# A change to a kernel

A Trainium2 kernel in raw Bass. Each change is traced through the code before it is run; then its result is given, and at the end why.

## The inputs

From the reference program:

~~~python
D_MODEL = 1024
BATCH = 1
SEQ = 512
DEPTH = 2
DEC_BATCH = 8
DEC_SEQ = 4
PAST_LEN = 1024
PAGE_SIZE = 128
N_ATTN_LAYERS = (DEPTH + 1) // 2
N_CONV_LAYERS = DEPTH // 2
A_WIDTH = D_MODEL // 2
HD_A = 64
H_A = A_WIDTH // (2 * HD_A)
DK_A = 2 * HD_A
DV_A = 2 * HD_A
B_WIDTH = D_MODEL - A_WIDTH
CONV_B_WIDTH = 31
C_WIDTH = D_MODEL
CONV_C_WIDTH = 3
IN_EVEN = 3 * A_WIDTH + 2 * B_WIDTH
N_GROUPS = 4
EXPERTS_PER_GROUP = 8
N_EXPERTS = N_GROUPS * EXPERTS_PER_GROUP
TOP_K_IN_GROUP = 2
F_EXPERT = 512
MOE_BLOCK = 128
Q_BLOCK = 128
ALIBI_MAX = 8.0
EPS = 1e-6
NEG_BIG = -1e30
kernel_name = 'hybrid_diffattn_conformer_shortconv_hmoe_step'
~~~

The reference program's inputs, by name, type and shape:

~~~text
x_prompt: float32 [1, 512, 1024]
x_sample: float32 [8, 4, 1024]
cache_k: float32 [1, 80, 128, 4, 128]
cache_v: float32 [1, 80, 128, 4, 128]
state_conv_b: float32 [1, 8, 30, 512]
state_conv_c: float32 [1, 8, 2, 1024]
page_table: int32 [8, 8]
c_prompt: float32 [1, 1024]
c_sample: float32 [8, 1024]
norm_mix_g: float32 [2, 1024]
norm_ffn_g: float32 [2, 1024]
w_ada: float32 [2, 1024, 6144]
b_ada: float32 [2, 6144]
w_in_a: float32 [1, 1024, 2560]
q_norm_g: float32 [1, 2, 64]
k_norm_g: float32 [1, 2, 64]
lam_q1: float32 [1, 64]
lam_k1: float32 [1, 64]
lam_q2: float32 [1, 64]
lam_k2: float32 [1, 64]
subln_g: float32 [1, 128]
convb_w: float32 [1, 31, 1, 512]
convb_b: float32 [1, 512]
convb_ln_g: float32 [1, 512]
convb_ln_b: float32 [1, 512]
w_out_a: float32 [1, 1024, 1024]
w_in_c: float32 [1, 1024, 3072]
convc_w: float32 [1, 3, 1, 1024]
w_out_c: float32 [1, 1024, 1024]
w_group: float32 [2, 1024, 4]
b_group: float32 [2, 4]
w_router: float32 [2, 1024, 32]
b_router: float32 [2, 32]
w_gate_up: float32 [2, 32, 1024, 1024]
w_down: float32 [2, 32, 512, 1024]
~~~

## The kernel

This version passes the check below. Parts that the changes do not touch are left out, as marked.

~~~python
from contextlib import ExitStack
import numpy as np
import concourse.bass as bass
from concourse import mybir
F32 = mybir.dt.float32
I32 = mybir.dt.int32
ALU = mybir.AluOpType
ACT = mybir.ActivationFunctionType
AX = mybir.AxisListType.X
P = 128
D = 1024
KD = D // P
TP, NSEQ, TS = 512, 8, 4
NS = NSEQ * TS
T = TP + NS
NT = TP // P + 1
LS = NT - 1
H, HD = 4, 64
PAST, PAGE = 1024, 128
NPG = PAST // PAGE
BW = 31
PAD = BW - 1
# ... lines 23 to 38 left out
C_ID, C_ONE, C_UP, C_I32, C_I32M, C_GRPM, C_I32N, C_ROW, C_FAR, C_PASS, C_EPS, C_SUM, NC = (
# ... lines 40 to 67 left out
def sample_bias():
# ... lines 69 to 77 left out
    to = np.arange(64)
# ... lines 79 to 81 left out
W_U, W_US, W_CV, W_V, W_RAW, W_SG = 0, 2168, 3256, 5432, 7992, 9528
W_N = W_SG + T
W_PT, W_E = W_RAW, W_CV
W_QB, W_S, W_KT, W_PS, W_OS, W_CM = 1216, 2240, 3296, 7992, 8568, 9592
# ... lines 86 to 92 left out
W_XG2, W_XT2, W_HH2, W_HT2, W_Y2, W_G2 = 6144, 7168, 7680, 7936, 8192, 8704
W_ROW = 2048
W_G, W_YB, W_SC, W_GS = 0, 1024, 2048, 8192
W_RA, W_RB = 9760, 8448
assert W_RA + KD * NS <= W_N and W_RB + KD * NS <= W_G2 and R_EX + 6 * 48 <= W_BP and W_G2 + D <= W_RA
def hybrid_step(nc, a, o):
    with ExitStack() as ctx:
# ... lines 100 to 106 left out
        hT = sb("hT", [P, KD, T])
        W = sb("W", [P, W_N])
        C = sb("C", [P, NC])
# ... lines 110 to 123 left out
        ps = ctx.enter_context(nc.psum_tensor("ps", [P, 8, 512], F32))
# ... lines 125 to 139 left out
        def bank(b, *dims, rows=P, at=0):
            v = ps[0:rows, b, at:at + int(np.prod(dims))]
            if len(dims) == 1:
                return v
            n = "abcd"[:len(dims)]
            return v.rearrange(f"p ({' '.join(n)}) -> p {' '.join(n)}", **dict(zip(n, dims)))
        uT, uS = w(W_U, 4, PAD + TP), w(W_US, 4, NSEQ, PAD + TS)
        cv, V, raw, sg = w(W_CV, 4, T), w(W_V, NT, 512), w(W_RAW, 3, 512), w(W_SG, T)
        hflat = Hb[:, :, :].rearrange("p a b -> p (a b)")
        QT = hflat[:, 0:H * T].rearrange("p (h t) -> p h t", h=H)
        KT = hflat[:, H * T:2 * H * T].rearrange("p (h t) -> p h t", h=H)
        sq = hflat[:, 2 * H * T:2 * H * T + 512]
        zT = hflat[:, 0:KD * T].rearrange("p (c t) -> p c t", c=KD)
        vS, vK, vN = w(W_VS, KD, NSEQ, 2 + TS), w(W_VK, KD, 2), w(W_VN, KD, NS)
        xg, xT = w(W_XG, 2, D), w(W_XT, 2, KD, P)
        hh, hhT, yh = w(W_HH, 2, 256), w(W_HT, 2, 2, P), w(W_Y, 2, 512)
        xg2, xT2 = w(W_XG2, D, rows=XC), w(W_XT2, KD, XC)
        hh2, hhT2, yh2 = w(W_HH2, P), w(W_HT2, 4, XC), w(W_Y2, 256)
        tflat = hT[:, :, :].rearrange("p c t -> p (c t)")
        def y_pair(i, k):
            at = 2 * i + k
            r = P if i < LS else NS
            if i < 2:
                return hflat[0:r, D * at:D * at + D]
            if i < LS:
                return W[0:r, D * (at - 4):D * (at - 4) + D]
            return tflat[0:r, D * (1 + k):D * (2 + k)]
        def store_rows(eng, at, y, done_sem, parts=2):
# ... lines 168 to 173 stand in the diff
            return slice(P * i, P * i + rows(i))
        def mod(l, m):
            return modT[:, MODS * KD * l + KD * m:MODS * KD * l + KD * m + KD, :]
        slot_in = [sem(f"slot_in{s}") for s in range(NSLOT)]
        v_in = [sem(f"v_in{j}") for j in range(2)]
# ... lines 179 to 185 stand in the diff
            "sp_q sp_kt sp_eva sp_evd sp_s sp_new sp_d sp_exp sp_pt sp_ptev sp_ov sp_oev sp_ot sp_h "
            "on_sq on_mm on_root on_ok ln_mm ln_x ln_sq ln_root ln_n out_dma "
            "bch_mm cg_ok z_ok vs_in vs_tr vs_ok vo_tr vo_ok dve carried rows_set pad_set c_in misc_in route_in").split()}
        per_layer = dict(rms1_sum=NT, rms1_root=1, rms1_inv=1, rms2_sum=NT, rms2_root=NT, xn_a=2, xn_d=3, tr1=KD + 1,
                         ev1a=4, ev1d=5, gate_mm=1, gate_ev=4, wo_mm=2 * NT, wo_mul=2 * NT, wo_add=2 * NT, bc_mm=1,
                         bc_ev=8, rep_ok=4, h_ok=NT, disp=32 * NT, tr2=2 * LS + 1, ev2a=2 * LS + 1, lg_mm=1,
                         r_dif=1, r_exp=1, r_ok=1, cnt_mm=1, idx_ok=1, bounds=1, gate2_mm=1,
                         gate2_ev=4, y_w1=NT, y_mul=NT, y_add=NT)
        L = {n: sem(n) for n in per_layer}
        def layer_wait(eng, l, name, n):
            eng.wait_ge(L[name], per_layer[name] * l + n)
        M = {n: sem("m_" + n) for n in "xt_mm xa_ok xd_ok g0_mm gu_mm silu_ok h_ok ht_mm ht_ok down_mm y_ok".split()}
        x_in, y_out = ([sem(f"{n}{j}") for j in range(2)] for n in ("x_rows_in", "y_rows_out"))
# ... lines 199 to 212 left out
            def link(ins):
                n[0] += 1
                ins.then_inc(S[name], 1)
                eng.wait_ge(S[name], n[0])
# ... lines 217 to 253 left out
        def _(sp):
            def load(s, src):
                sp.dma_start(ring[:, s, :].rearrange("p (k n) -> p k n", k=KD), src).then_inc(slot_in[s], 16)
# ... lines 257 to 269 left out
            for l in range(2):
                for dst, src in ((rb[:, l, 0:G], a["b_group"][l:l + 1, :].to_broadcast([P, G])),
# ... lines 272 to 274 left out
                    sp.dma_start(dst, src).then_inc(S["route_in"], 16)
            sp.wait_ge(S["page_in"], 16)
            ck = a["cache_k"][0].rearrange("n r h d -> n r (h d)")
            cvd = a["cache_v"][0].rearrange("n r h d -> n r (h d)")
            def cache(s, n, src):
                for g in range(NPG):
                    page = sp.value_load(pgt[0:1, n * NPG + g:n * NPG + g + 1], min_val=0, max_val=a["cache_k"].shape[1] - 1)
                    sp.dma_start(ring[:, s, 512 * g:512 * g + 512], src[page, :, :]).then_inc(slot_in[s], 16)
# ... lines 283 to 293 left out
            def experts(l):
                gu = a["w_gate_up"][l].rearrange("e (k p) n -> e p k n", p=P)
                dn = a["w_down"][l].rearrange("e (k p) n -> e p k n", p=P)
                def part(e, j, k):
                    src = gu[e, :, 4 * k:4 * k + 4, :] if k < 2 else dn[e, :, :, :]
                    sp.dma_start(ring[:, 3 * j + k, :].rearrange("p (k n) -> p k n", k=4), src).then_inc(
                        slot_in[3 * j + k], 16)
                for s in range(NSLOT):
                    if l == 0 and s < 4:
                        sp.wait_ge(S["sp_ov"], (6, 7, 5, 8)[s])
                    elif l == 0:
                        layer_wait(sp, 0, "wo_mm", NT if s == 5 else 2 * NT)
                    elif s < 2:
                        layer_wait(sp, 1, "wo_mm", NT * (s + 1))
# ... lines 308 to 310 left out
                def rows_in(p, j):
                    sp.wait_ge(M["xt_mm"], pdone(l, p - 2))
                    sp.dma_start(xg[:, j, :], x_dram[bass.ds(P * p, P), :]).then_inc(x_in[j], 16)
# ... lines 314 to 351 left out
        def _(pe):
            mm, tr = nc.tensor.matmul, nc.tensor.transpose
            def tile8(s):
                return ring[:, s, :].rearrange("p (k n) -> p k n", k=KD)
# ... lines 356 to 361 left out
            pe.wait_ge(S["c_ev"], 1)
            for c in range(KD):
                x = tr(ps[:, 7, 9 * c:9 * c + 9], W[0:9, W_C + P * c:W_C + P * c + P], ident[0:9, 0:9])
            x.then_inc(S["c_tr"], 1)
            pe.wait_ge(S["c_ev"], 2)
            pe.wait_ge(S["pad_set"], 2)
            def row_turns(it, s):
                n = NSLOT * it + s
                pe.wait_ge(S["row_ok"], n + 1)
                pe.wait_ge(S["ada_ev"], n + 1)
                carry(pe)
                for m in range(4):
                    x = mm(ps[:, 2 + s % 2, 9 * m:9 * m + 9], w(W_ROW, 2, 4, P)[:, s % 2, m, :], C[:, C_SUM:C_SUM + 9],
                           start=True, stop=True)
                x.then_inc(S["row_tr"], 1)
            pe.sem_inc(S["row_tr"], 2)
            pe.wait_ge(S["params_in"], 16 * 9)
            tr(ps[:, 6, 0:96], W[0:96, 0:P], ident[0:96, 0:96])
            tr(ps[:, 6, 96:165], W[0:69, P:2 * P], ident[0:69, 0:69])
            tr(ps[:, 6, 165:289], W[0:124, 2 * P:3 * P], ident[0:124, 0:124]).then_inc(S["prm_tr"], 1)
            with pe.Fori(0, 4) as it:
                for s in range(NSLOT):
                    pe.wait_ge(slot_in[s], 16 * it + 16)
                    if s >= 2:
                        pe.wait_ge(S["row_ok"], NSLOT * it + (s - 1))
                    for k in range(KD):
                        z = 32 * (k % 4)
                        x = mm(ps[z:z + 32, s % 2, :], cT[:, k, :], tile8(s)[:, k, :], start=(k < 4), stop=(k >= 4))
                    x.then_inc(slot_free[s], 1)
                    if s >= 1:
# ... lines 392 to 397 stand in the diff
                for c in range(KD):
                    if c >= 4:
                        layer_wait(pe, l, "ev1a" if c % 2 == 0 else "ev1d", (c - 4) // 2 + 1)
                    for i in range(4):
                        x = tr(ps[:, c % 4, P * i:P * i + P], Hb[:, i, P * c:P * c + P], ident)
                    x.then_inc(L["tr1"], 1)
                for c in range(KD):
                    x = tr(ps[:, 4, NS * c:NS * c + NS], Hb[0:NS, LS, P * c:P * c + P], ident[0:NS, 0:NS])
# ... lines 406 to 408 left out
            def spread(l, n, src, b0, at=W_RA):
                for c in range(KD):
                    mm(ps[:, b0 + c // 4, P * (c % 4):P * (c % 4) + P], src[:, c, 0:1].to_broadcast([P, P]), ident,
                       start=True, stop=True)
                layer_wait(pe, l, "rep_ok", n)
                for c in range(KD):
                    x = mm(ps[0:NS, b0 + 2 + c // 4, P * (c % 4):P * (c % 4) + P], w(at, KD, NS)[:, c, :], ident,
                           start=True, stop=True)
                return x
            def h_spreads(l):
                spread(l, 1, scT[:, 2 + l, :, :], 0)
                spread(l, 2, mod(l, 3), 4, W_RB).then_inc(L["bc_mm"], 1)
            def out_proj(l, yT, slots, arrived):
                for n, s in enumerate(slots):
# ... lines 423 to 430 stand in the diff
                        x.then_inc(L["wo_mm"], 1)
            norm_transposes(0)
            pe.wait_ge(slot_in[0], 80)
            pe.wait_ge(slot_in[1], 80)
            for m in range(4):
# ... lines 436 to 447 stand in the diff
                for c in range(4):
                    x = tr(ps[:, 6 + r, 120 * c:120 * c + 120], w(W_RAW + 512 * r, 4, P, rows=120)[:, c, :],
                           ident[0:120, 0:120])
            x.then_inc(S["st_tr"], 1)
            pe.wait_ge(S["st_ev"], 2)
            pe.wait_ge(S["u_ok"], 8)
            for u in range(3 * NT):
# ... lines 455 to 465 stand in the diff
                    r = rows(v % NT)
                    pe.wait_ge(S["tok_g"], v + 1)
                    if v >= 2:
                        pe.wait_ge(S["tok_ev"], v - 1)
                    for c in range(H):
                        x = tr(ps[:, 6 + v % 2, P * c:P * c + r], raw[0:r, v % 3, P * c:P * c + P], ident[0:r, 0:r])
                    x.then_inc(S["tok_tr"], 1)
            meet(pe, 1)
            for c in range(4):
                mm(ps[:, 0, :], ones, cv[:, c, 0:TP], start=(c == 0), stop=(c == 3))
            for c in range(4):
                x = mm(ps[:, 1, 0:NS], ones, cv[:, c, TP:T], start=(c == 0), stop=(c == 3))
            x.then_inc(S["ln_mm"], 1)
            pe.wait_ge(S["un_ok"], 1)
            for c in range(4):
                tr(ps[0:PAD, 6, P * c:P * c + P], uT[:, c, TP:TP + PAD], ident)
# ... lines 482 to 484 left out
            for c in range(4):
                pe.wait_ge(S["ln_sq"], c + 1)
                v = w(W_RAW, 2, T)[:, c % 2, :]
                mm(ps[:, 2, :], ones, v[:, 0:TP], start=(c == 0), stop=(c == 3), skip_group_check=True)
                x = mm(ps[:, 3, 0:NS], ones, v[:, TP:T], start=(c == 0), stop=(c == 3), skip_group_check=True)
# ... lines 490 to 499 left out
            def norm_sums(h):
                pe.wait_ge(S["on_sq"], h + 1)
                mm(ps[:, 6 + h % 2, :], ones, sq, start=True, stop=True).then_inc(S["on_mm"], 1)
# ... lines 503 to 568 left out
            def weights(g):
# ... lines 570 to 576 left out
                mm(ps[0:NS, 2, 64:128], w(W_S, PAST + NS)[:, PAST:PAST + NS], cm, start=True, stop=True).then_inc(
                    S["sp_pt"], 1)
            def values(i):
# ... lines 580 to 594 left out
                mm(ps[0:32, 6 + i % 2, :], pT[0:NS, NPG, at:at + 32], V[0:NS, LS, :], start=False, stop=True,
                   skip_group_check=True).then_inc(S["sp_ov"], 1)
# ... lines 597 to 639 left out
            mm(ps[:, 4, 0:H * NS], ones, sq[:, 0:H * NS], start=True, stop=True).then_inc(S["on_mm"], 1)
# ... lines 641 to 645 left out
            layer_wait(pe, 0, "gate_ev", 4)
            out_proj(0, hT, (5, 4), (80, 96))
            def ffn(l, k0):
                layer_wait(pe, l, "wo_mul", 2 * NT)
                def logits(i):
                    layer_wait(pe, l, "ev2a", min(2 * i + 2, 2 * LS + 1))
# ... lines 652 to 676 left out
                mm(ps[:, 6, 0:E * NT], upper, w(R_CC, E * NT), start=False, stop=True, skip_group_check=True).then_inc(
# ... lines 678 to 698 left out
                def pair_turns(lane, count, p):
                    pe.wait_ge(x_in[lane], count * 16 + (16 * (PAIRS // 2) * l + 16))
# ... lines 701 to 769 left out
            for c in range(KD):
                x = tr(ps[:, 7, 16 * c:16 * c + 16], w(W_ST, D, rows=16)[:, P * c:P * c + P], ident[0:16, 0:16])
            x.then_inc(S["vs_tr"], 1)
            pe.wait_ge(S["vs_ok"], 1)
            for c in range(KD):
                if c >= 2:
                    pe.wait_ge(S["z_ok"], c - 1)
                for s in range(3):
# ... lines 778 to 789 stand in the diff
                tr(ps[0:2, c // 4, P * (c % 4):P * (c % 4) + P], vK[:, c, :], ident)
            for c in range(KD):
                x = tr(ps[0:NS, 2 + c // 4, P * (c % 4):P * (c % 4) + P], vN[:, c, :], ident)
            x.then_inc(S["vo_tr"], 1)
            spread(1, 3, mod(1, 2), 4).then_inc(L["gate_mm"], 1)
            pe.wait_ge(S["vo_ok"], 4)
            out_proj(1, zT, (0, 1), (in1[0], in1[1]))
            ffn(1, 10)
        @block.scalar
        def _(act):
            fn = nc.scalar.activation
            def copy(out, src, **k):
                return fn(out, src, ACT.Copy, **k)
            def ld(dst, src, name="params_in"):
                act.dma_start(dst, src).then_inc(S[name], 16)
# ... lines 805 to 809 left out
            ld(W[0:1, W_C:W_C + D], a["c_prompt"], "c_in")
            ld(W[1:9, W_C:W_C + D], a["c_sample"], "c_in")
            ld(C[:, :], a["consts"], "c_in")
# ... lines 813 to 822 left out
            fn(W[0:9, W_C:W_C + D], W[0:9, W_C:W_C + D], ACT.Silu).then_inc(S["c_ev"], 1)
            act.wait_ge(S["c_tr"], 1)
            copy(cT[:, :, 0:9], bank(7, KD, 9)).then_inc(S["c_ev"], 1)
            act.dma_start(X[:, 0:4, :], a["x_prompt"][0].rearrange("(i p) d -> p i d", p=P)).then_inc(S["x_in"], 16)
            act.dma_start(X[0:NS, LS, :], a["x_sample"].rearrange("s t d -> (s t) d")).then_inc(S["x_in"], 16)
# ... lines 828 to 833 left out
            act.wait_ge(S["lam_sum"], 1)
            fn(lamw[:, 2:4], lamw[:, 0:2], ACT.Exp).then_inc(S["lam_exp"], 1)
            with act.Fori(0, 4) as it:
                for s in range(NSLOT):
                    n = NSLOT * it + s
                    act.wait_ge(slot_free[s], it + 2)
                    act.wait_ge(S["row_tr"], n + 1)
                    copy(w(W_ROW, 2, 512)[:, s % 2, :], ps[:, s % 2, :]).then_inc(S["row_ok"], 1)
            def root(out, src, n):
                return fn(out, src, ACT.Sqrt, scale=1.0 / n, bias=epsc[0:src.shape[0], :])
            def rms(l, r):
                for i in range(NT):
                    fn(Hb[0:rows(i), i, :], X[0:rows(i), i, :], ACT.Square,
                       accum_out=st[0:rows(i), i:i + 1]).then_inc(L[f"rms{r}_sum"], 1)
                layer_wait(act, l, f"rms{r}_sum", NT)
                root(st[:, 8:8 + NT], st[:, 0:NT], D).then_inc(L[f"rms{r}_root"], 1)
            def h_rows(l):
                layer_wait(act, l, "bc_mm", 1)
                for n, at in enumerate((W_AP, W_AS, W_BP, W_BS)):
                    r = NS if n % 2 else P
                    for z in range(2):
                        copy(w(at + 512 * z, 512, rows=r), ps[0:r, 2 * n + z, :]).then_inc(L["bc_ev"], 1)
            def norm(l):
                rms(l, 1)
                layer_wait(act, l, "rms1_inv", 1)
                for i in range(2):
                    fn(Hb[:, i, :], X[:, i, :], ACT.Copy, scale=st[:, 16 + i:17 + i]).then_inc(L["xn_a"], 1)
            def norm_ev(l):
                for c in range(0, KD, 2):
# ... lines 863 to 868 stand in the diff
                    copy(to[:, 512 * z:512 * z + 512], ps[:, b + z, :]).then_inc(L[name + "_ev"], 1)
                    copy(to_s[:, 512 * z:512 * z + 512], ps[0:NS, b + 2 + z, :]).then_inc(L[name + "_ev"], 1)
            act.wait_ge(S["x_in"], 32)
            act.wait_ge(S["pad_set"], 1)
            norm(0)
            meet(act, 0)
            for r in range(2):
# ... lines 876 to 887 stand in the diff
                fn((QT if v < NT else KT)[:, :, toks(i)], bank(6 + v % 2, H, P)[:, :, 0:r], ACT.Copy,
# ... lines 889 to 894 stand in the diff
                if u == 3 * NT - 1:
                    act.wait_ge(S["conv"], conv_done(3, BW))
                if u >= 2 * NT:
                    copy(V[0:r, i, :], ps[0:r, u % 4, :]).then_inc(S["tok_copy"], 1)
                    if u == 2 * NT:
                        tok_ev(u - 1)
                    continue
                if u >= 3:
                    act.wait_ge(S["tok_tr"], u - 2)
                if u - 3 >= NT:
                    act.wait_ge(S["kv_out"], 16 * (u - 3 - NT + 1))
                copy(raw[0:r, u % 3, :], ps[0:r, u % 4, :]).then_inc(S["tok_copy"], 1)
# ... lines 907 to 909 left out
                fn(sq[0:r, :], raw[0:r, u % 3, :], ACT.Square).then_inc(S["tok_sq"], 1)
# ... lines 911 to 918 left out
            copy(so[0:PAD, 0:512], ps[0:PAD, 6, :]).then_inc(S["uo_ev"], 1)
            copy(so[0:NS, 512:1024], ps[0:NS, 7, :]).then_inc(S["uo_ev"], 1)
            for c in range(4):
# ... lines 922 to 924 left out
                fn(w(W_RAW, 2, T)[:, c % 2, :], cv[:, c, :], ACT.Square).then_inc(S["ln_sq"], 1)
            act.wait_ge(S["ln_mm"], 5)
            root(sg[:, 0:TP], ps[:, 2, :], 512).then_inc(S["ln_root"], 1)
            root(sg[:, TP:T], ps[:, 3, 0:NS], 512).then_inc(S["ln_root"], 1)
# ... lines 929 to 932 left out
            act.dma_start(o["conv_b_prompt"][0, 0], so[0:PAD, 0:512]).then_inc(S["out_dma"], 16)
            act.dma_start(o["conv_b_sample"][0, :, 0:PAD - TS, :], a["state_conv_b"][0, :, TS:PAD, :]).then_inc(
                S["out_dma"], 16)
            for s in range(NSEQ):
                act.dma_start(o["conv_b_sample"][0, s, PAD - TS:PAD, :], so[TS * s:TS * s + TS, 512:1024]).then_inc(
                    S["out_dma"], 16)
            meet(act, 2)
            act.dma_start(x_dram.rearrange("(n p) d -> p n d", p=P), X[:, 0:1, :].to_broadcast([P, XR // P, D])).then_inc(
# ... lines 941 to 956 left out
            for u in range(4 * H):
# ... lines 958 to 963 left out
                copy(w(W_PT, 4, TP)[:, 0:i + 1, P * i:P * i + P], bank(4 + u % 2, i + 1, P)).then_inc(S["at_pt"], 1)
                if i == 3:
                    act.wait_ge(S["at_o"], h + 1)
                    copy(hT[:, h, 0:TP], ps[:, 6 + h % 2, :]).then_inc(S["at_ov"], 1)
                    act.wait_ge(S["at_ov"], h + 1)
                    fn(sq, hT[:, h, 0:TP], ACT.Square).then_inc(S["on_sq"], 1)
# ... lines 970 to 975 left out
            def keys(n, qs):
                for q in qs:
# ... lines 978 to 980 left out
                    copy(w(W_KT, 2 * H, 512)[:, q, :], ps[:, 4, :]).then_inc(S["sp_eva"], 1)
            def softmax(g):
                act.wait_ge(S["sp_d"], 5 * g + 4)
                fn(probs, probs, ACT.Exp, bias=st[:, 5:6], accum_out=st[:, 6:7]).then_inc(S["sp_exp"], 1)
            def weights(g):
# ... lines 986 to 988 left out
                copy(w(W_PS, 64 * NPG), ps[:, 3, :]).then_inc(S["sp_ptev"], 1)
                copy(w(W_PS + 64 * NPG, 64, rows=NS), ps[0:NS, 2, 64:128]).then_inc(S["sp_ptev"], 1)
            def values(i):
# ... lines 992 to 994 left out
                copy(w(W_OS, 2, 512)[:, i % 2, :], ps[:, 6 + i % 2, :]).then_inc(S["sp_oev"], 1)
# ... lines 996 to 1002 left out
            for n in range(5, NSEQ):
# ... lines 1004 to 1007 left out
            for i in range(4, NSEQ):
                values(i)
            meet(act, 4)
            fn(sq[:, 0:H * NS].rearrange("p (h t) -> p h t", h=H), hT[:, 0:H, TP:T], ACT.Square).then_inc(S["on_sq"], 1)
            act.wait_ge(S["on_mm"], H + 1)
            root(w(W_RN, H * NS), ps[:, 4, 0:H * NS], 2 * HD).then_inc(S["on_root"], 1)
            h_rows(0)
# ... lines 1015 to 1020 stand in the diff
                    fn(w(W_SC, D, rows=r), X[0:r, i, :], ACT.Square, accum_out=st[0:r, i:i + 1]).then_inc(L["rms2_sum"], 1)
                    layer_wait(act, l, "rms2_sum", i + 1)
                    root(st[0:r, 8 + i:9 + i], st[0:r, i:i + 1], D).then_inc(L["rms2_root"], 1)
                for i in range(LS):
                    for z in range(2):
                        layer_wait(act, l, "tr2", 2 * i + z + 1)
                        copy(hT[:, 4 * z:4 * z + 4, toks(i)], bank(2 * (i % 2) + z, 4, P)).then_inc(L["ev2a"], 1)
                layer_wait(act, l, "tr2", 2 * LS + 1)
                copy(hT[:, :, TP:T], bank(4, KD, NS)).then_inc(L["ev2a"], 1)
                layer_wait(act, l, "r_dif", 1)
                fn(st[:, 56:76], st[:, 56:76], ACT.Exp)
                fn(st[:, 76:81], st[:, 76:81], ACT.Exp).then_inc(L["r_exp"], 1)
                gates(l, "gate2", w(W_G2, D), tflat[0:NS, 0:D], 0)
# ... lines 1034 to 1036 left out
                def pair_turned(lane, count, p):
# ... lines 1038 to 1040 left out
                    copy(flat(xT[:, lane, 0:4, :]), ps[:, 0, :]).then_inc(M["xa_ok"], 1)
                def step(n, j, p, lane, nxt=None):
                    def one_pass(c):
                        act.wait_ge(F["products"], c * 4 + 2)
                        carry(act)
                        fn(hh2, ps[:, 2 + j, 0:P], ACT.Silu).then_inc(F["act"], 1)
# ... lines 1047 to 1053 left out
                    fn(hh[:, j, :], ps[:, 2 + j, 0:256], ACT.Silu).then_inc(M["silu_ok"], 1)
# ... lines 1055 to 1059 left out
                    copy(yh[:, j, :], ps[:, 5 + j, :]).then_inc(M["y_ok"], 1)
# ... lines 1061 to 1066 left out
                for i in range(NT):
                    act.wait_ge(y_in[i], 32 * (l + 1))
                    ya = y_pair(i, 0)
                    fn(ya, ya, ACT.Copy, scale=wts[0:rows(i), 0, i:i + 1]).then_inc(L["y_w1"], 1)
            ffn(0, 6)
            h_rows(1)
            meet(act, 8)
            act.dma_start(w(W_ST, D, rows=16), a["state_conv_c"][0].rearrange("s t c -> (s t) c")).then_inc(S["vs_in"], 16)
# ... lines 1075 to 1086 stand in the diff
                copy(tflat[0:2, 512 * z:512 * z + 512], ps[0:2, z, :]).then_inc(S["vo_ok"], 1)
                copy(tflat[0:NS, D + 512 * z:D + 512 * z + 512], ps[0:NS, 2 + z, :]).then_inc(S["vo_ok"], 1)
            act.wait_ge(S["vo_ok"], 4)
            act.dma_start(o["conv_c_prompt"][0, 0], tflat[0:2, 0:D]).then_inc(S["out_dma"], 16)
            for s in range(NSEQ):
                act.dma_start(o["conv_c_sample"][0, s], tflat[TS * s + 2:TS * s + 4, D:2 * D]).then_inc(S["out_dma"], 16)
# ... lines 1093 to 1095 left out
            for i in range(NT):
                layer_wait(act, 1, "y_add", i + 1)
                dst = o["y_prompt"][0, toks(i), :] if i < LS else o["y_sample"].rearrange("s t d -> (s t) d")
# ... lines 1099 to 1101 left out
        def _(dve):
            v = nc.vector
            link = linker(dve, "dve")
            tt, ts, stt = v.tensor_tensor, v.tensor_scalar, v.scalar_tensor_tensor
# ... lines 1106 to 1118 left out
            v.tensor_copy(lamw[:, 6:7], lamw[:, 0:1]).then_inc(S["lam_sum"], 1)
            dve.wait_ge(S["lam_exp"], 1)
            link(stt(out=neglam, in0=lamw[:, 3:4], scalar=-LAM_INIT, in1=lamw[:, 2:3], op0=ALU.add, op1=ALU.subtract))
            dve.wait_ge(S["prm_tr"], 1)
# ... lines 1123 to 1131 left out
            dve.sem_inc(S["ada_ev"], 2)
            with dve.Fori(0, 4) as it:
                for s in range(NSLOT):
                    dve.wait_ge(S["row_tr"], NSLOT * it + (s + 3))
                    tt(modT[:, bass.ds(it * 24 + 4 * s, 4), :], bank(2 + s % 2, 4, 9),
                       b3(bT[:, bass.ds(it * 24 + 4 * s, 4)], 9), ALU.add).then_inc(S["ada_ev"], 1)
            dve.wait_ge(S["ada_ev"], 4 * NSLOT + 2)
# ... lines 1139 to 1143 left out
            def norm_ev(l):
# ... lines 1145 to 1149 left out
                hs = hT[:, :, TP:T].rearrange("p c (s t) -> p c s t", t=TS)
                link(tt(hs, bank(4, KD, NSEQ, TS), b3(scT[:, l, :, 1:9], TS), ALU.mult))
                tt(hs, hs, b3(mod(l, 0)[:, :, 1:9], TS), ALU.add).then_inc(L["ev1d"], 1)
            link(v.memset(uT[:, :, 0:PAD], 0.0))
            norm_ev(0)
            def conv_step(n):
# ... lines 1156 to 1158 left out
                to = V[:, c if c < 3 else LS, :] if k % 2 else cv[:, c, 0:TP]
                if k >= 2:
                    dve.wait_ge(S["conv"], n - (1 if k < BW else 0))
                if k == 0:
                    x = ts(to, uT[:, c, 0:TP], cbw[:, 0, c:c + 1], cbb[:, c:c + 1], ALU.mult, ALU.add)
                elif k == 1:
                    x = ts(to, uT[:, c, 1:1 + TP], cbw[:, 1, c:c + 1], None, ALU.mult)
                elif k < BW:
                    x = stt(out=to, in0=uT[:, c, k:k + TP], scalar=cbw[:, k, c:c + 1], in1=to, op0=ALU.mult, op1=ALU.add)
                else:
                    x = tt(cv[:, c, 0:TP], cv[:, c, 0:TP], to, ALU.add)
                x.then_inc(S["conv"], 1)
# ... lines 1171 to 1177 stand in the diff
                        conv_step(n)
            dve.wait_ge(S["st_tr"], 1)
            for r in range(2):
                v.tensor_copy(uS[:, :, 4 * r:4 * r + 4, 0:PAD], bank(6 + r, 4, 4, PAD)).then_inc(S["st_ev"], 1)
            dve.wait_ge(S["st_ev"], 2)
            dve.wait_ge(S["u_ok"], 8)
            for u in range(2 * NT):
                r = rows(u % NT)
                dve.wait_ge(S["tok_sq"], u + 1)
                v.tensor_reduce(st[0:r, 24:32], sq[0:r, :].rearrange("p (g d) -> p g d", d=HD), AX, ALU.add).then_inc(
# ... lines 1188 to 1190 left out
                rv = raw[0:r, u % 3, :].rearrange("p (g d) -> p g d", d=HD)
                tt(rv, rv, b3(st[0:r, 40:48], HD), ALU.mult).then_inc(S["tok_n"], 1)
                for n in range(3 * WITH_U + WITH_QK * u, min(3 * WITH_U + WITH_QK * (u + 1), len(steps))):
                    conv_step(n)
            for c in range(4):
                for t in range(TS):
                    tmp = sg[:, 0:NSEQ * BW].rearrange("p (s k) -> p s k", k=BW)
                    link(tt(tmp, uS[:, c, :, t:t + BW], cbw[:, :, c].unsqueeze(1).to_broadcast([P, NSEQ, BW]), ALU.mult))
                    link(v.tensor_reduce(cv[:, c, TP + t:T:TS], tmp, AX, ALU.add))
                link(ts(cv[:, c, TP:T], cv[:, c, TP:T], cbb[:, c:c + 1], None, ALU.add))
            meet(dve, 1)
            v.tensor_copy(w(W_SG, 4, NSEQ, TS), uS[:, :, :, PAD:PAD + TS]).then_inc(S["un_ok"], 1)
# ... lines 1203 to 1210 left out
            for c in range(4):
                tt(cv[:, c, :], cv[:, c, :], sg, ALU.mult).then_inc(S["ln_n"], 1)
# ... lines 1213 to 1228 left out
            def norm_scale(h):
# ... lines 1230 to 1232 left out
                stt(out=hT[:, h, 0:TP], in0=hT[:, h, 0:TP], scalar=subg, in1=r, op0=ALU.mult, op1=ALU.mult).then_inc(
# ... lines 1234 to 1259 left out
            sb_, bs = w(W_S, PAST + NS), w(0, W_QB)
# ... lines 1261 to 1291 left out
            def gather(i):
                n = order_v[i]
                dve.wait_ge(S["sp_ot"], i + 1)
                v.tensor_copy(hT[:, 0:H, TP + TS * n:TP + TS * n + TS], bank(3, H, TS)).then_inc(
# ... lines 1296 to 1311 left out
            def repeat(src, at=W_RA):
                v.tensor_copy(w(at, KD, NSEQ, TS), b3(src[:, :, 1:9], TS)).then_inc(L["rep_ok"], 1)
# ... lines 1314 to 1316 left out
            def h_tile(l, i):
# ... lines 1318 to 1324 left out
                tt(hv, hv, w(W_BP if i < LS else W_BS, D, rows=r), ALU.add).then_inc(L["h_ok"], 1)
# ... lines 1326 to 1329 left out
            stt(out=hT[:, 0:H, TP:T], in0=hT[:, 0:H, TP:T], scalar=subg, in1=rn, op0=ALU.mult, op1=ALU.mult).then_inc(
# ... lines 1331 to 1334 left out
            def out_mul(l):
                layer_wait(dve, l, "gate_ev", 4)
                for u in range(2 * NT):
                    z, i = divmod(u, NT)
                    layer_wait(dve, l, "wo_mm", u + 1)
                    if u >= 2:
                        layer_wait(dve, l, "wo_add", u - 1)
                    tt(w(W_YB, 2, 512, rows=rows(i))[:, u % 2, :], ps[0:rows(i), u % 4, :],
                       w((W_G if i < LS else W_GS) + 512 * z, 512, rows=rows(i)), ALU.mult).then_inc(L["wo_mul"], 1)
# ... lines 1344 to 1346 left out
            def ffn(l, k0):
# ... lines 1348 to 1389 left out
                tt(cum[:, NT, :], cum[:, NT - 1, :], cc[:, NT - 1, :], ALU.add).then_inc(L["r_ok"], 1)
# ... lines 1391 to 1428 left out
                def step(n, j, p, lane, nxt=None):
                    def one_pass(c):
# ... lines 1431 to 1435 left out
                        tt(hh2, hh2, ps[:, 2 + j, P:2 * P], ALU.mult).then_inc(F["dve"], 1)
# ... lines 1437 to 1444 left out
                    tt(hh[:, j, :], hh[:, j, :], ps[:, 2 + j, 256:512], ALU.mult).then_inc(M["h_ok"], 1)
# ... lines 1446 to 1456 left out
                for i in range(NT):
# ... lines 1458 to 1460 left out
                    tt(ya, ya, w(W_G2, D) if i < LS else tflat[0:NS, 0:D], ALU.mult).then_inc(L["y_mul"], 1)
# ... lines 1462 to 1465 left out
            vp, y3 = w(W_VP, 2 + TP), w(W_Y3, T)
            link(v.memset(vp[:, 0:2], 0.0))
            dve.wait_ge(S["vs_tr"], 1)
            v.tensor_copy(vS[:, :, :, 0:2], bank(7, KD, NSEQ, 2)).then_inc(S["vs_ok"], 1)
# ... lines 1470 to 1481 stand in the diff
                link(ts(y3s, vS[:, c, :, 0:TS], ccw[:, 0, c:c + 1], None, ALU.mult))
                for k in (1, 2):
                    link(stt(out=y3[:, 0:TP], in0=vp[:, k:k + TP], scalar=ccw[:, k, c:c + 1], in1=y3[:, 0:TP],
                             op0=ALU.mult, op1=ALU.add))
# ... lines 1486 to 1492 stand in the diff
            ffn(1, 10)
        @block.gpsimd
        def _(pool):
            g = nc.gpsimd
            meet(pool, 0)
            for u in range(2 * NT):
# ... lines 1499 to 1501 left out
                rv = raw[0:r, u % 3, :].rearrange("p (h d) -> p h d", h=H)
                g.tensor_tensor(rv, rv, qkg[0:r, u // NT:u // NT + 1, :].to_broadcast([r, H, P]), ALU.mult).then_inc(
                    S["tok_g"], 1)
                if u >= NT:
                    pool.wait_ge(S["tok_g"], u + 1)
                    if u > NT:
                        pool.wait_ge(S["kv_out"], 16 * (u - NT))
                    dst = (o["k_prompt"][0, 0, toks(i)].rearrange("t h d -> t (h d)") if i < LS
                           else o["k_sample"][0].rearrange("s t h d -> (s t) (h d)"))
                    pool.dma_start(dst, raw[0:r, u % 3, :]).then_inc(S["kv_out"], 16)
            for i in range(NT):
                pool.wait_ge(S["tok_copy"], 2 * NT + i + 1)
                dst = (o["v_prompt"][0, 0, toks(i)].rearrange("t h d -> t (h d)") if i < LS
                       else o["v_sample"][0].rearrange("s t h d -> (s t) (h d)"))
                pool.dma_start(dst, V[0:rows(i), i, :]).then_inc(S["kv_out"], 16)
            pool.wait_ge(S["kv_out"], 32 * NT)
# ... lines 1518 to 1524 left out
            pool.wait_ge(S["page_in"], 16)
# ... lines 1526 to 1596 left out
    given.update(consts=constants(), prompt_bias=prompt_bias(), sample_bias=sample_bias(), slot_numbers=slot_numbers())
# ... lines 1598 to 1605 left out
~~~

## The check

Each version is built for the chip and then run in the instruction-level simulator with its race detector on. The run must end, and the outputs must be finite and agree with the reference within bounds. A version can fail by a data race, a semaphore race, a deadlock, NaN or inf, wrong values, a read of memory that it has not written, or a refusal by the build. The simulator fills memory that was never written with NaN and refuses most reads of bytes that still belong to an earlier tile.

## Change 1, to the kernel above

~~~diff
--- before.py
+++ after.py
@@ -168,6 +168,8 @@
             r, n = P // parts, D // parts
             for z in range(parts):
                 eng.dma_start(x_dram[at, n * z:n * z + n], y[r * z:r * z + r, :]).then_inc(done_sem, 16)
+        SMP_U, SMP_QKV, SMP_WO, SMP_IN = 0, 2, (5, 13), 7
+        smp_rows = (W[0:P, W_G2:W_G2 + 512], W[0:P, W_G2 + 512:W_G2 + 1024], sq)
         def rows(i):
             return P if i < LS else NS
         def toks(i):
@@ -179,7 +181,7 @@
         slot_free = [sem(f"slot_free{s}") for s in range(NSLOT)]
         phase_end = sem("phase_end")
         S = {n: sem(n) for n in (
-            "params_in x_in page_in c_tr c_ev row_ok row_tr prm_tr lam_sum lam_exp ada_ev "
+            "params_in x_in page_in c_tr c_ev smp_mm smp_ok row_ok row_tr prm_tr lam_sum lam_exp ada_ev "
             "u_mm u_sig u_ok u_state st_tr st_ev conv un_ok uo_tr uo_ev "
             "tok_mm tok_copy tok_sq tok_ss tok_root tok_n tok_g tok_tr tok_ev kv_out "
             "bias_in at_s at_b at_m at_e at_p at_tr at_pt at_o at_ov "
@@ -392,6 +394,17 @@
                         row_turns(it, s - 1)
                 row_turns(it, NSLOT - 1)
             meet(pe, 0)
+            def sample_strips(b, src, s):
+                for k in range(KD):
+                    z = 32 * (k % 4)
+                    x = mm(ps[z:z + 32, b, :], src[:, k, TP:T], tile8(s)[:, k, :], start=(k < 4), stop=(k >= 4),
+                           skip_group_check=True)
+                x.then_inc(S["smp_mm"], 1)
+            def strip_turn(to, rowbuf, m):
+                return mm(to, rowbuf[:, P * m:P * m + P], C[:, C_SUM:C_SUM + NS], start=True, stop=True)
+            def strip_sum(n, to, rowbuf):
+                pe.wait_ge(S["smp_ok"], n + 1)
+                return mm(to, C[:, C_SUM:C_SUM + NS], rowbuf, start=True, stop=True)
             def norm_transposes(l):
                 layer_wait(pe, l, "xn_a", 2)
                 layer_wait(pe, l, "xn_d", 3)
@@ -423,8 +436,14 @@
                     pe.wait_ge(slot_in[s], arrived[n])
                     for i in range(NT):
                         u = n * NT + i
+                        if i == LS - 1:
+                            layer_wait(pe, l, "gate_ev", 4)
+                            sample_strips(4 + n, yT, s)
                         if u >= 4:
                             layer_wait(pe, l, "wo_mul", u - 3)
+                        if i == LS:
+                            strip_sum(SMP_WO[l] + n, ps[0:NS, u % 4, :], smp_rows[n]).then_inc(L["wo_mm"], 1)
+                            continue
                         for k in range(KD):
                             x = mm(ps[0:rows(i), u % 4, :], yT[:, k, toks(i)], tile8(s)[:, k, :],
                                    start=(k == 0), stop=(k == KD - 1))
@@ -436,12 +455,16 @@
                 if m >= 2:
                     pe.wait_ge(S["u_ok"], 2 * (m - 1))
                 for s in range(2):
+                    if m == 0:
+                        sample_strips(6 + s, hT, s)
                     ws = tile8(s)[:, :, P * m:P * m + P]
                     for k in range(KD):
-                        mm(ps[:, 2 * (m % 2) + s, :], ws[:, k, :], hT[:, k, 0:TP], start=(k == 0), stop=(k == KD - 1))
-                    for k in range(KD):
-                        x = mm(ps[:, 4 + m % 2, NS * s:NS * s + NS], ws[:, k, :], hT[:, k, TP:T],
-                               start=(k == 0), stop=(k == KD - 1))
+                        x = mm(ps[:, 2 * (m % 2) + s, :], ws[:, k, :], hT[:, k, 0:TP], start=(k == 0), stop=(k == KD - 1))
+                if m == 0:
+                    pe.wait_ge(S["smp_ok"], SMP_U + 2)
+                    for q in range(4):
+                        for s in range(2):
+                            x = strip_turn(ps[:, 4, 64 * q + NS * s:64 * q + NS * s + NS], hflat[:, 512 * s:512 * s + 512], q)
                 x.then_inc(S["u_mm"], 1)
             pe.wait_ge(S["u_state"], 32)
             for r in range(2):
@@ -455,11 +478,15 @@
                 s, i = 2 + u // NT, u % NT
                 if i == 0:
                     pe.wait_ge(slot_in[s], 80)
+                if i == LS - 1:
+                    sample_strips(5, hT, s)
                 if u >= 4:
                     pe.wait_ge(S["tok_copy"], u - 3)
-                for k in range(KD):
-                    x = mm(ps[0:rows(i), u % 4, :], hT[:, k, toks(i)], tile8(s)[:, k, :],
-                           start=(k == 0), stop=(k == KD - 1))
+                if i == LS:
+                    x = strip_sum(SMP_QKV + u // NT, ps[0:NS, u % 4, :], sg[:, 0:512] if u < 2 * NT else raw[:, 2, :])
+                else:
+                    for k in range(KD):
+                        x = mm(ps[:, u % 4, :], hT[:, k, toks(i)], tile8(s)[:, k, :], start=(k == 0), stop=(k == KD - 1))
                 x.then_inc(S["tok_mm"], 1)
                 v = u - 1
                 if 0 <= v < 2 * NT:
@@ -778,12 +805,18 @@
                     r = 3 * (c // 4) + s
                     if c % 4 == 0:
                         pe.wait_ge(slot_in[r], in0[r] + 16 * PAIRS + 16)
+                        if s:
+                            pe.wait_ge(S["smp_ok"], SMP_IN + r)
+                        sample_strips(3, hT, r)
                     ws = tile8(r)[:, :, P * (c % 4):P * (c % 4) + P]
                     for k in range(KD):
-                        mm(ps[:, 4 * (c % 2) + s, :], ws[:, k, :], hT[:, k, 0:TP], start=(k == 0), stop=(k == KD - 1))
-                    for k in range(KD):
-                        x = mm(ps[:, 4 * (c % 2) + 3, NS * s:NS * s + NS], ws[:, k, :], hT[:, k, TP:T],
-                               start=(k == 0), stop=(k == KD - 1))
+                        x = mm(ps[:, 4 * (c % 2) + s, :], ws[:, k, :], hT[:, k, 0:TP], start=(k == 0), stop=(k == KD - 1))
+                if c % 4 == 0:
+                    pe.wait_ge(S["smp_ok"], SMP_IN + 3 * (c // 4) + 3)
+                    for q in range(4):
+                        for s in range(3):
+                            at = 3 * NS * q + NS * s
+                            x = strip_turn(ps[:, 7 if c < 4 else 3, at:at + NS], smp_rows[s], q)
                 x.then_inc(S["bch_mm"], 1)
             meet(pe, 9)
             for c in range(KD):
@@ -863,6 +896,9 @@
                     layer_wait(act, l, "tr1", c + 1)
                     fn(hT[:, c, 0:TP], ps[:, c % 4, :], ACT.Identity, scale=scT[:, l, c, 0:1],
                        bias=mod(l, 0)[:, c, 0:1]).then_inc(L["ev1a"], 1)
+            def sample_row(n, b, to):
+                act.wait_ge(S["smp_mm"], n + 1)
+                copy(to, ps[:, b, :]).then_inc(S["smp_ok"], 1)
             def gates(l, name, to=w(W_G, D), to_s=w(W_GS, D, rows=NS), b=4):
                 layer_wait(act, l, name + "_mm", 1)
                 for z in range(2):
@@ -876,12 +912,14 @@
                 act.dma_start(w(W_RAW + 512 * r, 512, rows=120),
                               a["state_conv_b"][0, 4 * r:4 * r + 4].rearrange("s t c -> (s t) c")).then_inc(S["u_state"], 16)
             norm_ev(0)
+            for s in range(2):
+                sample_row(SMP_U + s, 6 + s, hflat[:, 512 * s:512 * s + 512])
             for m in range(4):
                 act.wait_ge(S["u_mm"], m + 1)
                 if m >= 1:
                     act.wait_ge(S["u_ok"], 2 * m)
                 fn(sg[:, 0:TP], ps[:, 2 * (m % 2) + 1, :], ACT.Sigmoid).then_inc(S["u_sig"], 1)
-                fn(sg[:, TP:T], ps[:, 4 + m % 2, NS:2 * NS], ACT.Sigmoid).then_inc(S["u_sig"], 1)
+                fn(sg[:, TP:T], ps[:, 4, 64 * m + NS:64 * m + 2 * NS], ACT.Sigmoid).then_inc(S["u_sig"], 1)
             def tok_ev(v):
                 i, r = v % NT, rows(v % NT)
                 act.wait_ge(S["tok_tr"], v + 1)
@@ -889,6 +927,10 @@
                    scale=HD ** -0.5 if v < NT else 1.0).then_inc(S["tok_ev"], 1)
             for u in range(3 * NT):
                 i, r = u % NT, rows(u % NT)
+                if i == LS - 1:
+                    if u > 2 * NT:
+                        act.wait_ge(S["kv_out"], 16 * (8 - NT + 1))
+                    sample_row(SMP_QKV + u // NT, 5, sg[:, 0:512] if u < 2 * NT else raw[:, 2, :])
                 act.wait_ge(S["tok_mm"], u + 1)
                 if u == 2 * NT:
                     act.wait_ge(S["conv"], conv_done(2, BW))
@@ -1015,6 +1057,8 @@
             gates(0, "gate", b=0)
             meet(act, 5)
             def ffn(l, k0):
+                for n in range(2):
+                    sample_row(SMP_WO[l] + n, 4 + n, smp_rows[n])
                 for i in range(NT):
                     r = rows(i)
                     layer_wait(act, l, "wo_add", NT + i + 1)
@@ -1075,12 +1119,15 @@
             norm(1)
             norm_ev(1)
             for c in range(KD):
+                if c % 4 == 0:
+                    for s in range(3):
+                        sample_row(SMP_IN + 3 * (c // 4) + s, 3, smp_rows[s])
                 act.wait_ge(S["bch_mm"], c + 1)
                 if c >= 2:
                     act.wait_ge(S["z_ok"], c - 1)
                 g = w(W_CG, 2, T)[:, c % 2, :]
                 copy(g[:, 0:TP], ps[:, 4 * (c % 2) + 1, :]).then_inc(S["cg_ok"], 1)
-                copy(g[:, TP:T], ps[:, 4 * (c % 2) + 3, NS:2 * NS]).then_inc(S["cg_ok"], 1)
+                copy(g[:, TP:T], ps[:, 7 if c < 4 else 3, 3 * NS * (c % 4) + NS:3 * NS * (c % 4) + 2 * NS]).then_inc(S["cg_ok"], 1)
             meet(act, 9)
             act.wait_ge(S["vo_tr"], 1)
             for z in range(2):
@@ -1171,7 +1218,7 @@
             for m in range(4):
                 dve.wait_ge(S["u_sig"], 2 * m + 2)
                 tt(uT[:, m, PAD:PAD + TP], ps[:, 2 * (m % 2), :], sg[:, 0:TP], ALU.mult).then_inc(S["u_ok"], 1)
-                tt(uS[:, m, :, PAD:PAD + TS], bank(4 + m % 2, NSEQ, TS), sg[:, TP:T].rearrange("p (s t) -> p s t", t=TS),
+                tt(uS[:, m, :, PAD:PAD + TS], bank(4, NSEQ, TS, at=64 * m), sg[:, TP:T].rearrange("p (s t) -> p s t", t=TS),
                    ALU.mult).then_inc(S["u_ok"], 1)
                 if m < 3:
                     for n in range(WITH_U * m, WITH_U * (m + 1)):
@@ -1470,12 +1517,12 @@
             dve.wait_ge(S["vs_ok"], 1)
             y3s = y3[:, TP:T].rearrange("p (s t) -> p s t", t=TS)
             for c in range(KD):
-                b = 4 * (c % 2)
+                b, bs, at = 4 * (c % 2), 7 if c < 4 else 3, 3 * NS * (c % 4)
                 g = w(W_CG, 2, T)[:, c % 2, :]
                 dve.wait_ge(S["cg_ok"], 2 * c + 2)
                 link(tt(vp[:, 2:2 + TP], g[:, 0:TP], ps[:, b + 2, :], ALU.mult))
                 link(tt(vS[:, c, :, 2:2 + TS], g[:, TP:T].rearrange("p (s t) -> p s t", t=TS),
-                        bank(b + 3, NSEQ, TS, at=2 * NS), ALU.mult))
+                        bank(bs, NSEQ, TS, at=at + 2 * NS), ALU.mult))
                 link(v.tensor_copy(vK[:, c, :], vp[:, TP:TP + 2]))
                 link(v.tensor_copy(vN[:, c, :].rearrange("p (s t) -> p s t", t=TS), vS[:, c, :, 2:2 + TS]))
                 link(ts(y3[:, 0:TP], vp[:, 0:TP], ccw[:, 0, c:c + 1], None, ALU.mult))
@@ -1486,7 +1533,7 @@
                     link(stt(out=y3s, in0=vS[:, c, :, k:k + TS], scalar=ccw[:, k, c:c + 1], in1=y3s,
                              op0=ALU.mult, op1=ALU.add))
                 link(tt(zT[:, c, 0:TP], y3[:, 0:TP], ps[:, b, :], ALU.mult))
-                tt(zT[:, c, TP:T], y3[:, TP:T], ps[:, b + 3, 0:NS], ALU.mult).then_inc(S["z_ok"], 1)
+                tt(zT[:, c, TP:T], y3[:, TP:T], ps[:, bs, at:at + NS], ALU.mult).then_inc(S["z_ok"], 1)
             meet(dve, 9)
             repeat(mod(1, 2))
             out_mul(1)
~~~

### Trace

1. Hunks in order.
 - Setup: adds `SMP_*` numbers and `smp_rows` (two W ranges and `sq`).
 - Semaphores: adds `smp_mm` and `smp_ok`.
 - PE helpers: `sample_strips`, `strip_turn`, `strip_sum`, the last two using `C[:, C_SUM:C_SUM + NS]`.
 - PE `out_proj`: strips into bank 4+n at i=3, and a strip sum at i=4.
 - PE u stage: strips in banks 6 and 7, turned sums in bank 4.
 - PE token stage: strips in bank 5, rows in `sg` or `raw[:, 2, :]`.
 - PE layer 1 input projection: strips in bank 3, sums in bank 7 (c<4) or bank 3.
 - ACT: `sample_row` copies in the u, token, `ffn` and layer 1 stages, and new sample banks for the sigmoid and `cg`.
 - DVE: matching sample banks in the u and z stages.

2. Counts. The PE issues strips in the order u 0,1; qkv 2,3,4; wo layer 0 5,6; in-projection 7..12; wo layer 1 13,14. That matches `SMP_U, SMP_QKV, SMP_WO, SMP_IN = 0, 2, (5, 13), 7`. ACT takes the same order, each time with `act.wait_ge(S["smp_mm"], n + 1)`. `strip_sum(n)` waits for `smp_ok` n+1. Each semaphore has one incrementing engine, so the counts agree.

3. Strip arithmetic. For k=0..3, z is 0, 32, 64, 96 with start true; k=4..7 add to the same quadrants. The Trainium skill's PSUM page says that `first_mm` clears the bank only on the quadrants written, so the four groups in one bank do not disturb each other. Each quadrant holds a partial sum of 32 rows. Summing them needs 32 columns of identity stacks at `C_SUM`. The old use in `row_turns` took 9 columns. The constants and the value of `NC` are left out, so neither width nor contents can be confirmed.

4. u stage. Is hflat 0..1023 free? It is Hb tile 0, whose transposes precede the strips on the PE, and ACT writes after `smp_mm`. The PE waits for `SMP_U + 2` before `strip_turn`. Bank 4 receives 64q+32s up to column 255. DVE reads 64m and ACT reads 64m+32, and the PE writes no more to bank 4 while these run. ACT at m waits `u_ok` 2m before its reads, and DVE waits `u_sig` 2m+2, so ACT and DVE alternate on the bank. The state transposes write banks 6 and 7 after the PE has seen `smp_ok` 2. This closes.

5. Token stage, u=3: strips go to bank 5 and ACT writes `sg[:, 0:512]`. The last DVE reader of `sg` counted `u_ok` 8, and the PE waited for 8 before the loop. At u=4 the PE waits `smp_ok` 3. At u=8 the row is rewritten after the PE's u=4 read, since `smp_mm` follows it. DVE next writes `sg` as `tmp` only after `tok_sq` 10, which depends on `tok_mm` 10, the last reader. ACT's new wait stands where it already waited for `tok_mm` u+1, so it adds no cycle.

6. u=13: the row is `raw[:, 2, :]`. Its last tenant is u=8 (8%3=2), the fourth k store. ACT waits 16*(8-5+1)=64. Pool waits `16 * (u - NT)` before each further store: 16, 32, 48, 64, so 64 can only mean four finished stores. The PE's transpose of v=8 was issued at u=9, before the strips. This closes.

7. `out_proj`, layer 0, banks. Rows use banks u%4, and strips use banks 4 and 5 after `layer_wait(pe, l, "gate_ev", 4)`. Layer 0's gates leave banks 0..3 and layer 1's leave banks 4..7; both are evacuated when `gate_ev` is 4. Banks are safe.

8. `out_proj`, SBUF. `smp_rows[0]` is `W[0:P, W_G2:W_G2 + 512]`, columns 8704..9215. `smp_rows[1]` is 9216..9727, below W_RA=9760. What else is live there? `W_G, W_YB, W_SC, W_GS = 0, 1024, 2048, 8192`, and `gates` has the default `to_s=w(W_GS, D, rows=NS)`: columns 8192..9215 on 32 rows. Its z=1 half, written by `copy(to_s[:, 512 * z:512 * z + 512], ...)`, is 8704..9215, exactly the columns of `smp_rows[0]`.

9. Is that half dead when the row is written? ACT runs `gates(0, "gate", b=0)`, then `meet(act, 5)`, then in `ffn` `sample_row(SMP_WO[l] + n, 4 + n, smp_rows[n])`. For n=0 it replaces the z=1 sample gate on rows 0..31 with strip 0's partial product. The DVE reader is `w((W_G if i < LS else W_GS) + 512 * z, 512, rows=rows(i))`.
 - u=0..3: W_G, columns 0..511, untouched.
 - u=4 (z=0, i=4): 8192..8703, untouched.
 - u=5..8: W_G+512.
 - u=9 (z=1, i=4): 8704..9215, overwritten.

10. Could DVE read before the overwrite? At u=9 it waits for `wo_mm` 10. The PE gives that increment after `strip_sum(SMP_WO[0] + 1, ...)`, which waits `smp_ok` 7. ACT's row 0 copy gives the sixth `smp_ok` and row 1's the seventh. So the write always precedes the read and is ordered with it. There is no race, and every schedule multiplies the sample projection's second half by a partial sum instead of the gate.

11. Does something restore the gate? `gates` is called once for "gate" before `ffn(0, 6)` in the printed lines, and gate2 writes later. The product goes through W_YB into the sample residual, columns 512..1023, and on to `y_sample`. The numbers are finite. Layer 1 uses the same `out_mul` and `smp_rows[0]`; its ACT gate call is left out.

12. Layer 1 in-projection. At c=0 and c=4, strips pass through bank 3 one at a time, each later one waiting for `SMP_IN + r`. At c=4 the turned sums enter bank 3 after `smp_ok` 13, while c=3's sample values stay in bank 7. Columns reach 96*3+96=384. `sq` starts at hflat 4352, where zT ends, so it is clear. The c=4 strips need `z_ok` 3, which ACT's c=2 work already allows. The layer 1 addresses of `W_CG`, `W_VP` and `W_Y3` are left out, so their distance from `smp_rows` cannot be settled.

13. Weighing. The certain fault is the W_GS overlap with `smp_rows[0]`: ordered, finite, and on the output path of both the layer 0 residual and later stages. The width of the `C_SUM` block and the unseen layer 1 ranges are only possible faults. The forecast is finite wrong values in the sample rows.

Verdict before the run: it gives wrong values (chance of passing: 5 in 100).

### Result

The version failed with a data race.

~~~text
PsumBankConflict: PSUM bank conflict (core 0): Activation READ(ps) and the earlier DVE READ(ps) both use PSUM bank 7, partitions 0-31, and nothing orders them: the earlier instruction is DVE instruction #729 and engine Activation is only synchronized with DVE instructions through #717.
Prior Instruction I-12228 : DVE TensorTensor wait:S[dve]>=204 out=[dt.float32@Hb_set+512:[[5120, 128], [1, 32]]] in=[dt.float32@W_set+2114:[[10072, 128], [1, 32]], dt.float32@ps_set+3584:[[4096, 128], [1, 32]]] op=AluOpType.mult  update:S[z_ok]++1
Current Instruction I-9147 : ACT Activation out=[dt.float32@W_set+1570:[[10072, 128], [1, 32]]] in=[dt.float32@ps_set+3712:[[4096, 128], [1, 32]], 0, 1, 0] func=ActivationFunctionType.Copy  update:S[cg_ok]++1
~~~

## Trying a fix

The message pairs two reads of bank 7, rows 0-31. ps_set+3584 is column 0: DVE's closing `tt(zT[:, c, TP:T], ...)` at c=0, #729. ps_set+3712 is column 128 = 96+32: ACT's sample `copy` at c=1. ACT knows DVE only through #717, as its `z_ok` wait starts at c=2 with c-1. Four steps now share one bank through `7 if c < 4 else 3`; before, neighbours alternated. A repair needs `z_ok` c before the sample copy; placed there, it leaves the prompt copy early. Steps 8 to 10 hold too: `smp_rows[0]` covers the `W_GS` half 8704..9215 that DVE reads at u=9. In `out_proj`, `sq` is likely idle and lies outside W and past `zT`, so both ends take it as row 0.

~~~diff
--- before.py
+++ after.py
@@ -443,5 +443,5 @@
                             layer_wait(pe, l, "wo_mul", u - 3)
                         if i == LS:
-                            strip_sum(SMP_WO[l] + n, ps[0:NS, u % 4, :], smp_rows[n]).then_inc(L["wo_mm"], 1)
+                            strip_sum(SMP_WO[l] + n, ps[0:NS, u % 4, :], smp_rows[2 - n]).then_inc(L["wo_mm"], 1)
                             continue
                         for k in range(KD):
@@ -1059,5 +1059,5 @@
             def ffn(l, k0):
                 for n in range(2):
-                    sample_row(SMP_WO[l] + n, 4 + n, smp_rows[n])
+                    sample_row(SMP_WO[l] + n, 4 + n, smp_rows[2 - n])
                 for i in range(NT):
                     r = rows(i)
@@ -1128,4 +1128,6 @@
                 g = w(W_CG, 2, T)[:, c % 2, :]
                 copy(g[:, 0:TP], ps[:, 4 * (c % 2) + 1, :]).then_inc(S["cg_ok"], 1)
+                if c >= 1:
+                    act.wait_ge(S["z_ok"], c)
                 copy(g[:, TP:T], ps[:, 7 if c < 4 else 3, 3 * NS * (c % 4) + NS:3 * NS * (c % 4) + 2 * NS]).then_inc(S["cg_ok"], 1)
             meet(act, 9)
~~~

Count c of `z_ok` means DVE has finished step c-1, whose own wait is `cg_ok` 2c, already given, so no cycle arises; DVE's step c still waits for `cg_ok` 2c+2. The two engines therefore alternate on the sample bank. Moving row 0 to `sq` keeps the sample gate whole, and `zT` ends at 4352, where `sq` begins. The risks are left-out lines that use that part of `Hb`, or layer 1 ranges under `smp_rows`. A pass is likely. Chance of passing: 83 in 100.

The patched version passed the check.

The pass confirms that the added `z_ok` wait orders the two reads; nothing was run on a chip. It cures the fault and keeps the change, but ACT's sample copy no longer overlaps DVE's previous step. At c=4 the wait exceeds the need, since the copy reads bank 3 and DVE's c=3 reads bank 7. That `sq` is idle in `out_proj` was a guess, since lines that may use it are left out, and no run tested that move alone.

## Why change 1 failed

The deciding rule, in the message and the Trainium skill's PSUM page, is that two engines may not touch one bank and quadrant unordered, two reads included. Before the change, bank `4 * (c % 2) + 3` made a lag of one turn enough. The page measured the error and wrong data for such reads on trn2, so on a chip the run could end with that error and wrong outputs; this kernel was not run there.

The trace in hindsight. Step 12 went wrong. It checked PE writes and columns ("c=3's sample values stay in bank 7") but never set ACT's read at c+1 beside DVE's reads at c. The printed `7 if c < 4 else 3` in both engines, with `if c >= 2: act.wait_ge(S["z_ok"], c - 1)`, shows the overlap. Step 4 had made exactly this test for bank 4, where `u_ok` 2*m orders the two reads, and step 12 did not repeat it.

Steps 8 to 11 found an overlap of `smp_rows[0]` with the sample gate at 8704 to 9215. By the code it stands, and likely gives wrong values, but the version failed on the conflict and no comparison of outputs is shown, so its effect is not confirmed. The patched version does not have it: `out_proj` takes `sq` for row 0. Step 13 ranked it first because the bank conflict was missing from the list.

To carry over. When a change gathers values that alternated between two PSUM banks into one bank, compare each engine's reads at turn c+1 with the other engine's reads at turn c: a wait that lags one turn no longer separates them, and two unordered reads in the same quadrant of that bank can collide too.
